# A change to a kernel

A Trainium2 kernel in Tile. Each change is traced through the code before it is run; then its result is given, and at the end why.

## The inputs

From the reference program:

~~~python
D_MODEL = 1024
BATCH = 1
SEQ = 512
DEPTH = 1
GRID_W = 64
CTX_LEN = 256
NORM_EPS = 1e-6
N_MOD = 6
NA_HEADS = 16
NA_HEAD_DIM = 64
NA_WIDTH = NA_HEADS * NA_HEAD_DIM
NA_KH = 8
NA_KW = 16
ROPE_BASE = 10000.0
SSD_WIDTH = 2 * D_MODEL
SSD_HEAD_DIM = 64
SSD_HEADS = SSD_WIDTH // SSD_HEAD_DIM
SSD_GROUPS = 4
SSD_STATE = 128
SSD_CONV = 5
SSD_CHUNK = 128
SSD_XBC = SSD_WIDTH + 2 * SSD_GROUPS * SSD_STATE
N_EXPERTS = 16
EXPERT_FF = 2048
EC_CAPACITY_FACTOR = 2
IN_COLS = 3 * NA_WIDTH + SSD_WIDTH + SSD_XBC + 2 * SSD_HEADS + 2 * D_MODEL
DEPTH_2 = 2
HEAD_DIM = 64
N_HEADS = D_MODEL // HEAD_DIM
N_HEADS_A = N_HEADS // 4
N_HEADS_B = N_HEADS // 4
N_HEADS_C = N_HEADS - N_HEADS_A - N_HEADS_B
WIDTH_A = N_HEADS_A * HEAD_DIM
WIDTH_B = N_HEADS_B * HEAD_DIM
WIDTH_C = N_HEADS_C * HEAD_DIM
DIFF_DIM = HEAD_DIM // 2
ROPE_THETA = 500000.0
ROPE_FRACTION = 4
Q_BLOCK = 128
MOBA_BLOCK = 256
MOBA_TOPK = 3
MOBA_Q_CHUNK = 32
SW_BLOCK = 128
CONV_WIDTH = 3
EPS = 1e-6
def setup_inputs(seed=0):
    out = dict(first_inputs(seed))
    for name, value in second_inputs(seed + 1).items():
        if name != "x":
            out[name + "_2"] = value
    return out
def setup_inputs(seed=0):
    import zlib
    import numpy as np
    out = dict(_drawn_inputs(seed))
    spreads = {}
    factors = {'norm_post_ffn': 7.358,
     'na_rpb': 8.0,
     'ssd_d_skip': 3.347,
     'g_mix_2': 3.477,
     'lambda_k1_2': 4.677,
     'lambda_q2_2': 3.232,
     'lambda_k2_2': 3.15,
     'g_diff_2': 5.768,
     'g_ffn_2': 3.087,
     'conv_b_2': 5.911,
     'g_final_2': 2.839}
    for name, (base, spread) in spreads.items():
        noise = np.random.default_rng([zlib.crc32(name.encode()), seed]).standard_normal(out[name].shape)
        drawn = base * np.exp(spread * noise) if base else spread * noise
        out[name] = jnp.asarray(drawn.astype(out[name].dtype))
    for name, factor in factors.items():
        out[name] = (out[name] * factor).astype(out[name].dtype)
    return out
~~~

## The kernel

This version passes the check below. Parts that the changes do not touch are left out, as marked.

~~~python
import math
from contextlib import ExitStack
import numpy as np
import concourse.bass as bass
import concourse.tile as tile
from concourse import mybir
F32 = mybir.dt.float32
F32R = mybir.dt.float32r
I32 = mybir.dt.int32
AF = mybir.ActivationFunctionType
ALU = mybir.AluOpType
AX = mybir.AxisListType
# ... lines 13 to 49 left out
    for kind, (hd, h) in enumerate(((64, 8), (32, 4))):
# ... lines 51 to 58 left out
    mult = (dist <= 128).astype(int) + (dist % 4 == 0) + (dist % 16 == 0)
# ... lines 60 to 102 left out
class Stream:
    def __init__(self, kb, pool, raw_bufs, pair_bufs, raw_k=4):
        self.kb, self.nc, self.pool, self.raw_k = kb, kb.nc, pool, raw_k
# ... lines 106 to 123 left out
    def add(self, u):
# ... lines 125 to 135 left out
        last = {}
        for i, s in enumerate(u.steps):
            last[s[0]] = i
        u.last = {}
# ... lines 140 to 143 left out
    def pump(self, force=False):
        nc = self.nc
        moved = True
        while moved:
# ... lines 148 to 160 left out
            while (not self.stop and self.pair_i < len(self.pair_q) and self.pair_live < self.pair_max
                   and self.pair_q[self.pair_i][0] < self.raw_i
                   and (force or self.raw_q[self.pair_q[self.pair_i][0]][4] + self.wait <= self.count)):
                ri, k, kn, key, nco, lastk = self.pair_q[self.pair_i]
# ... lines 165 to 169 left out
                src = raw[:, k:k + kn, :nco]
# ... lines 171 to 182 left out
    def low(self):
        if self.rest is None:
            return
        key, eng, src, wh, wl, kn, nco, ri = self.rest
# ... lines 187 to 253 left out
class KB:
    def __init__(self, tc, A, out):
        self.tc, self.nc, self.A, self.out = tc, tc.nc, A, out
        self.ps_es = None
        self.rot = []
    def warm(self, tag, n, after=None):
        ps = self.bank([128, 512], F32, tag, "warm")
# ... lines 261 to 264 left out
    def banks(self, **n):
# ... lines 266 to 269 left out
        self.ps_pool = self.ps_es.enter_context(
            self.tc.tile_pool(name="psum", bufs=1, space=PSUM, reuse_waits="tile"))
    def bank(self, shape, dt, tag, name):
        if tag == "g" and self.rot:
            self.rot.append(self.rot.pop(0))
            tag = self.rot[-1]
        return self.ps_pool.tile(shape, dt, tag=tag, name=name, bufs=self.ps_n[tag])
    def mm3(self, ps, l, lh, r, rh, first, last, skip=False):
        nc = self.nc
        nc.tensor.matmul(ps, l, r, start=first, stop=False, skip_group_check=skip)
        nc.tensor.matmul(ps, l, rh, start=False, stop=False, skip_group_check=skip)
        nc.tensor.matmul(ps, lh, r, start=False, stop=last, skip_group_check=skip)
    def group_b(self, u, c0, acts, n, evac, tag="g", kc=8, k0=0, p0=0):
# ... lines 283 to 293 left out
        ps = {}
# ... lines 295 to 308 left out
    def group_a(self, u, acts, ncols, evac, tag="g", kc=8, p0=0):
# ... lines 310 to 327 left out
        V, w = self.nc.vector, self.nw[h]
# ... lines 329 to 337 left out
    def norm_turn(self, h, tags, between=(), each=None):
        nc = self.nc
        between = list(between)
# ... lines 341 to 390 left out
    def angles(self, pool):
        nc, V = self.nc, self.nc.vector
        self.trig = pool.tile([128, T], F32, name="trig")
        fr = pool.tile([12, 1], F32, name="freq")
        nc.scalar.dma_start(fr, self.A["freq"])
        tl = lambda nm, tag: pool.tile([128, T], F32, tag=tag, bufs=2, name=nm)[:12]
        pi = pool.tile([128, T], I32, tag="tmp", bufs=2, name="posi")[:12]
        nc.scalar.dma_start(pi, bc_rows(self.A["pos"], T, 12))
        a, n, nh, nl = tl("a", "yh"), tl("n", "yh"), tl("nh", "yl"), tl("nl", "yl")
        big = 1.5 * 2.0 ** 23
        V.tensor_copy(a, pi)
        V.tensor_scalar(a, a, fr, None, op0=ALU.mult)
        def rnd(dst, src, scale):
            V.tensor_scalar(dst, src, scale, None, op0=ALU.mult)
            V.tensor_scalar(dst, dst, big, None, op0=ALU.add)
            V.tensor_scalar(dst, dst, -big, None, op0=ALU.add)
        rnd(n, a, 1 / (2 * math.pi))
        rnd(nh, n, 1 / 2048)
        V.scalar_tensor_tensor(nl, nh, -2048.0, n, op0=ALU.mult, op1=ALU.add)
        rest, parts = 2 * math.pi, []
        for bits in (8, 19, 30):
            q = math.floor(rest * 2 ** bits) / 2 ** bits
            parts.append(q)
            rest -= q
        for q in parts + [rest]:
            V.scalar_tensor_tensor(a, nh, -2048.0 * q, a, op0=ALU.mult, op1=ALU.add)
            V.scalar_tensor_tensor(a, nl, -q, a, op0=ALU.mult, op1=ALU.add)
        lim = 3.1415925
        V.tensor_scalar(a, a, lim, -lim, op0=ALU.min, op1=ALU.max)
        V.scalar_tensor_tensor(n, a, -1.0, a, op0=ALU.mult, op1=ALU.min)
        V.tensor_scalar(n, n, math.pi / 2, None, op0=ALU.add)
        nc.scalar.activation(self.trig[32:44], a, AF.Sin)
        nc.scalar.activation(self.trig[:12], n, AF.Sin)
    def rsqrt(self, v, n, pool, bufs=2):
# ... lines 425 to 428 left out
    def rsqrt_ops(self, v, n, pool, bufs=2, tag=None):
        V = self.nc.vector
# ... lines 431 to 476 left out
def first_block(kb, es, after):
    nc, tc, A = kb.nc, kb.tc, kb.A
    V, S, G, P = nc.vector, nc.scalar, nc.gpsimd, nc.tensor
    keep = es.enter_context(tc.tile_pool(name="keep", bufs=1))
    ident = keep.tile([128, 128], F32, name="ident")
    S.dma_start(ident, A["ident"])
    kb.ident = ident
# ... lines 484 to 486 left out
    kb.st = st
    kb.banks(g=2, s=2, t=1, m=2, o=1)
    PS = kb
# ... lines 490 to 530 left out
    for t in (4, 5, 0, 1, 2, 3):
        src = A["x"][128 * t:128 * t + 128] if t < 4 else A["ctx"][128 * (t - 4):128 * (t - 4) + 128]
# ... lines 533 to 565 left out
        ps = PS.bank([128, 512], F32, "gsm"[n % 3], "xTp")
# ... lines 567 to 582 left out
    def modulate(v, src, hi, lo, each):
        def scale(k):
            V.tensor_scalar(src[:, k], src[:, k], gsc[:, v, k:k + 1], shc[:, v, k:k + 1], op0=ALU.mult, op1=ALU.add)
# ... lines 586 to 598 left out
    px = pxx.enter_context(tc.tile_pool(name="px", bufs=1, reuse_waits="tile"))
# ... lines 600 to 605 left out
    def conv(ps, n, ch, acc, first=True, rest=True):
# ... lines 607 to 616 left out
        ps = []
# ... lines 618 to 637 left out
    def dt_ops(t0, nt):
# ... lines 639 to 644 left out
        def turn():
            b["t"] = PS.bank([128, 512], F32, "m", "dtn")[:, :n]
            for t in range(nt):
                P.transpose(b["t"][:, 64 * t:64 * t + 64], dtT[:, 128 * (t0 + t):128 * (t0 + t) + 128], ident[:64, :64])
            tt(th(xr), th(b["t"]), dtb[:, None, :].to_broadcast([128, nt, 64]), op=ALU.add)
# ... lines 650 to 707 left out
    def ctx_states(g):
        xd = {}
        def turn(t):
            ps = PS.bank([128, 512], F32, "tm"[t], "xn")
            for j in range(4):
                P.transpose(ps[:, 128 * j:128 * j + 128], xcs[g][:, j, 128 * t:128 * t + 128], ident)
            for dr in range(2):
                hd = dr * 32 + 8 * g
                xd[dr, t] = pc2.tile([128, 512], F32, tag="xd", bufs=4, name="xd")
                V.tensor_tensor(hv(xd[dr, t]), hv(ps), bch(ddc[:, t, hd:hd + 8]), op=ALU.mult)
# ... lines 718 to 727 left out
    def ada_load2(i):
        ada_t[i] = px.tile([128, 4, 512], F32, tag="aw", bufs=3, name="aw2")
        c0 = 2048 + 2048 * (i // 8)
# ... lines 731 to 772 left out
    kb.rot = ["g", "s"]
# ... lines 774 to 860 left out
    kb.rot = []
# ... lines 862 to 892 left out
    def na_s(i):
# ... lines 894 to 910 left out
        if not b:
# ... lines 912 to 916 left out
            for lo in (False, True):
                for m in range(2):
                    r = slice(64 * m, 64 * m + 64) if lo else slice(0, 128)
                    q, k = e["q"][r, m], e["kl"][r] if lo else e["k"][:, m]
                    P.matmul(u["ps"][m][:, 256:], q[:, T:], k[:, T:], start=False, stop=lo,
                             skip_group_check=True)
# ... lines 923 to 932 left out
            p_ = pv.tile([128, 512], F32, tag="P", bufs=4, name="P")
            view = lambda a: a[:, o:].rearrange("p (a k) -> p a k", a=nb)
            V.tensor_tensor_reduce(out=view(p_), in0=view(u["ps"][s]), in1=mask_ap(n, s, b), scale=-0.125, scalar=3e38,
                                   op0=ALU.add, op1=ALU.min, accum_out=neg)
# ... lines 937 to 961 left out
    def na_pv(i):
# ... lines 963 to 968 left out
        for x in (2, 3, 0, 1):
            for s in range(2):
                c0 = 128 * (n % 2) + 64 * s
# ... lines 972 to 980 left out
                P.matmul(ov, l, pt_[:, 128 * x:128 * x + 128], start=b == 0 and x == 2, stop=x == 1,
                         skip_group_check=True)
# ... lines 983 to 990 left out
    def bc_unit(g):
# ... lines 992 to 1003 left out
        def nat_b():
# ... lines 1005 to 1008 left out
            S.activation(e["bn"], ps, AF.Copy)
# ... lines 1010 to 1012 left out
    def xs_unit(g):
        u = Unit([([(0, A["w_in"][512 * i:512 * i + 512, OXBC + 512 * g:OXBC + 512 * g + 512])], 4) for i in range(2)], 512)
        e = SG[g]
        def ev(j):
            def f(ps):
# ... lines 1018 to 1020 left out
                if j == 3:
                    S.activation(e["xs"], e["xs"], AF.Silu)
# ... lines 1023 to 1026 left out
    def gate_early(n, pool, tag):
        u = Unit([([(0, A["w_in"][512 * i:512 * i + 512, OG + 512 * n:OG + 512 + 512 * n])], 4) for i in range(2)], 512)
        def ev(j):
            def f(ps):
                t_ = pool().tile([128, T], F32, tag=tag, bufs=2, name="gate")
                S.activation(t_, ps, AF.Tanh, scale=0.5)
# ... lines 1033 to 1093 left out
    S.activation(ah, acs[:, 0:4], AF.Copy)
    V.tensor_tensor(al, acs[:, 0:4], ah.bitcast(F32), op=ALU.subtract)
    nv = nat.rearrange("p dg c h -> p c dg h")
    for i, s_ in enumerate((ah.bitcast(F32), al, ah.bitcast(F32), al)):
        V.tensor_copy(nv[:, :, :, 8 * i:8 * i + 8], s_.rearrange("p c (dg h) -> p c dg h", h=8))
    def z_unit(g):
        u = Unit([([(0, A["w_in"][512 * i:512 * i + 512, OZ + 512 * g:OZ + 512 * g + 512])], 4) for i in range(2)], 512)
        e = SG[g]
        def ev(j):
            def f(ps):
                t_ = p2.tile([128, T], F32, tag="th", bufs=2, name="th")
                uu = e["xs"][:, j]
                S.activation(t_, ps, AF.Tanh, scale=0.5)
# ... lines 1107 to 1125 left out
    def ssd_pre(g):
# ... lines 1127 to 1133 left out
        for dr in range(2):
            tp = PS.bank([128, 512], F32, "m", "natT")
            P.transpose(tp[:, :128], nat[:, 4 * dr + g].rearrange("p c h -> p (c h)"), ident)
# ... lines 1137 to 1139 left out
            S.activation(ts, tp[:, :128], AF.Copy)
            V.tensor_scalar(lt, tp[:, :128], sel[:, 16:17], sel[:, 17:18], op0=ALU.mult, op1=ALU.add)
            LR.append((lt, rh))
            def rows(hs, ts=ts, rh=rh):
                for h in hs:
                    S.activation(rh[:, h], ts, AF.Identity, scale=sel[:, h:h + 1], bias=sel[:, 8 + h:9 + h])
            for i in range(4):
                e["rows"].append(lambda i=i, f=rows: f((2 * i, 2 * i + 1)))
        for i in range(8):
            st.defer(RW[0] + RW[1] * i, lambda: e["rows"] and e["rows"].pop(0)())
    def ssd_core(g, fill):
        e = SG[g]
        hd = [dr * 32 + 8 * g for dr in range(2)]
# ... lines 1153 to 1156 left out
        def state_xd(dr, c):
            xd = p2.tile([128, 512], F32, tag="xd", bufs=2, name="xd")
            G.tensor_tensor(hv(xd), hv(xdt[dr][:, c]), bch(dte[:, c, hd[dr]:hd[dr] + 8]), op=ALU.mult)
            pre[dr, c] = xd
        def state_hm(dr, c):
            hm = p2.tile([128, 512], F32, tag="hm", bufs=1, name="hm")
            G.tensor_tensor(hv(hm), hv(hst[dr][c]), bch(cdec[:, c, hd[dr]:hd[dr] + 8]), op=ALU.mult)
            pre["hm"] = hm
        def state(dr, c):
            sp = PS.bank([128, 512], F32, "m", "stp")
            P.matmul(sp, e["bn"][:, 128 * c:128 * c + 128], pre.pop((dr, c)), start=True, stop=True)
            n = c + 1 if dr == 0 else c - 1
            hst[dr][n] = p2.tile([128, 512], F32, tag=f"h{dr}", bufs=2 if dr == 0 else 4, name="h")
            V.tensor_tensor(hst[dr][n], pre.pop("hm"), sp, op=ALU.add)
        state_hm(1, 3)
        for c in (3, 2, 1, 0):
            ps = PS.bank([128, 512], F32, "t", "xn")
            for j in range(4):
                P.transpose(ps[:, 128 * j:128 * j + 128], e["xs"][:, j, 128 * c:128 * c + 128], ident)
            for dr in (1, 0):
                V.tensor_tensor(hv(xdt[dr][:, c]), hv(ps), bch(dtv[:, c, hd[dr]:hd[dr] + 8]), op=ALU.mult)
# ... lines 1178 to 1188 left out
        while e["rows"]:
            e["rows"].pop(0)()
        Y = {}
        def cb(c):
            ps = PS.bank([128, 512], F32, "m", "cb")
            tk = slice(128 * c, 128 * c + 128)
# ... lines 1195 to 1199 left out
        def decay(c, dr):
            for hh in range(2):
# ... lines 1202 to 1205 left out
                S.activation(ps, ps, AF.Relu, scale=-1.0)
                S.activation(m.rearrange("p h l -> p (h l)"), ps, AF.Exp, scale=-1.0)
                V.tensor_tensor(m, m, Y[c]["cb"][:, dr, None, :].to_broadcast([128, 4, 128]), op=ALU.mult)
                Y[c]["m"][dr, hh] = m
        def off(c):
            tt = []
            tk = slice(128 * c, 128 * c + 128)
            for dr in range(2):
# ... lines 1214 to 1216 left out
                V.tensor_tensor(hv(t_), hv(ps), bch(Eac[:, c, hd[dr]:hd[dr] + 8]), op=ALU.mult)
                tt.append(t_)
            G.tensor_tensor(tt[0], tt[0], tt[1], op=ALU.add)
            Y[c]["off"] = tt[0]
        def diag(c, dr):
# ... lines 1222 to 1224 left out
            for h in range(8):
                r0 = 64 * (h % 2)
                P.matmul(y[r0:r0 + 64, 128 * (h // 2):128 * (h // 2) + 128], xdt[dr][:, c, 64 * h:64 * h + 64],
                         Y[c]["m"].get((dr, h // 4))[:, h % 4], start=dr == 0 and h < 2, stop=False, skip_group_check=True)
        def close(c):
            y = Y[c]["y"]
            for j in range(4):
                P.matmul(y[:, 128 * j:128 * j + 128], Y[c]["off"][:, 128 * j:128 * j + 128], ident, start=False, stop=True,
                         skip_group_check=True)
# ... lines 1234 to 1265 left out
    def gate_unit(n, dst, c0):
        u = Unit([([(0, A["w_in"][512 * i:512 * i + 512, c0 + 512 * n:c0 + 512 * n + 512])], 4) for i in range(2)], 512)
# ... lines 1268 to 1300 left out
    kb.banks(g=4, t=2, m=2)
# ... lines 1302 to 1307 left out
    p3b = p3x.enter_context(tc.tile_pool(name="p3b", bufs=1, reuse_waits="tile"))
# ... lines 1309 to 1315 left out
    def load():
        if todo:
            n, k = key = todo.pop(0)
            loads[key] = t_ = p3b.tile([128, T], F32, tag="ld", bufs=4, name="ld")
            (nc.sync if n == "o" and k < 4 else S).dma_start(t_, sp_na[k] if n == "o" else sp_y[k // 4, :, k % 4])
    def split(src, nm, pool):
        hi, lo = (pool.tile([128, T], F32R, tag="act", bufs=16 if pool is not p3b else 22, name=nm + c) for c in "hl")
        S.activation(hi, src, AF.Copy)
        V.tensor_tensor(lo, src, hi.bitcast(F32), op=ALU.subtract)
        return hi, lo
    def o_prep(k):
        if k:
            load()
        oa[k] = split(loads.pop(("o", k)), "o", p3b)
    def y_prep(k):
        load()
        t_ = loads.pop(("y", k))
        V.scalar_tensor_tensor(t_, t_, cols[:, 80 + k:81 + k], RB[:, k // 4], op0=ALU.mult, op1=ALU.mult)
        ya[k] = split(t_, "y", py if k < 8 else p3b)
# ... lines 1335 to 1339 left out
    def col2():
        for p_, j0, dst, b in ((0, 2, sh2, 32), (1, 0, gs2, 40)):
            ps = PS.bank([128, 512], F32, "t", "c2")
            for m in range(4):
                P.transpose(ps[:, 128 * m:128 * m + 128], mod[:, p_, 128 * m:128 * m + 128], ident)
# ... lines 1345 to 1349 left out
        ps = PS.bank([128, 512], F32, "m", "shw")
# ... lines 1351 to 1355 left out
    def branch_unit(w, r0, n, acts, ev):
        u = Unit([([(0, A[w][r0 + 512 * i:r0 + 512 * i + 512, 512 * n:512 * n + 512])], 4) for i in range(2)], 512)
        for j in range(4):
            kb.group_b(u, 128 * j, acts, T, lambda ps, j=j: ev(4 * n + j, ps))
        return st.add(u)
    def out_unit(n):
        u = Unit([([(0, A["w_out"][512 * i:512 * i + 512, 512 * n:512 * n + 512])], 4) for i in range(2)], 512)
        def ev(t):
            def f(ps):
                S.activation(mix[:, t, 512 * n:512 * n + 512], ps, AF.Copy)
# ... lines 1366 to 1373 left out
        V.tensor_tensor(U_[k], U_[k], ps, op=ALU.mult)
    def ev_s(half):
        def f(k, ps):
# ... lines 1377 to 1380 left out
            else:
# ... lines 1382 to 1384 left out
                S.activation(hi, t_, AF.Copy)
# ... lines 1386 to 1406 left out
    py = yx.enter_context(tc.tile_pool(name="py", bufs=1, side="right", reuse_waits="tile"))
# ... lines 1408 to 1423 left out
    px = rx.enter_context(tc.tile_pool(name="px", bufs=1, side="right", reuse_waits="tile"))
# ... lines 1425 to 1458 left out
    def x1_chain(t, us):
        v = pr.tile([128, 3], F32, tag="v3", bufs=2, name="v3")
        n = len(us)
        for i, u in enumerate(us):
            V.tensor_copy(v[:, i:i + 1], late_q.pop(u))
# ... lines 1464 to 1468 left out
        if t is not None:
            for c in range(2 if t == 3 else 1):
                o = slice(512 * c, 512 * c + 512) if t == 3 else slice(0, D)
                V.scalar_tensor_tensor(mix[:, t, o], mix[:, t, o], r[:, n - 1:n], R1[:, o], op0=ALU.mult, op1=ALU.mult)
                (V if t == 3 else G).tensor_tensor(X[:, t, o], X[:, t, o], mix[:, t, o], op=ALU.add)
        return {u: r[:, i:i + 1] for i, u in enumerate(us)}
    def logits(u, r):
        V.scalar_tensor_tensor(aff[:, u], logit[u][:, :16], r, shw, op0=ALU.mult, op1=ALU.add)
    def halves(u, r, pool):
        S.activation(hh[:, u], X[:, u], AF.Copy, scale=r)
        if pool:
            S.activation(mix[:, u], X[:, u], AF.Copy, scale=r)
# ... lines 1481 to 1496 left out
    def router(t):
        hT = [pr.tile([128, 512], F32, tag="hT", bufs=4, name="hT") for _ in range(2)]
        hTs[t] = hT
        for i in range(2):
            ps = PS.bank([128, 512], F32, "t", "hTp")
            for k in range(4):
                P.transpose(ps[:, 128 * k:128 * k + 128], X[:, t, 512 * i + 128 * k:512 * i + 128 * k + 128], ident)
            if i and t != 2:
                V.tensor_copy(hT[i], ps)
            else:
                S.activation(hT[i], ps, AF.Copy)
    def router2(t):
        hT = hTs.pop(t)
# ... lines 1510 to 1513 left out
    r1 = late_q.pop("r1")
# ... lines 1515 to 1520 left out
    V.tensor_reduce(m4, aff, axis=AX.X, op=ALU.max)
    V.tensor_tensor(aff, aff, b16(m4), op=ALU.subtract)
# ... lines 1523 to 1525 left out
    V.tensor_reduce(m4, aff, axis=AX.X, op=ALU.add)
    V.reciprocal(m4, m4)
    V.tensor_tensor(aff, aff, b16(m4), op=ALU.mult)
    wk = pr.tile([128, D], F32, tag="row", bufs=2, name="wk")[:16, :T]
    cum = pr.tile([128, D], F32, tag="row", bufs=2, name="cum")[:16, :T]
    ps = PS.bank([128, 512], F32, "t", "affT")
    for t in range(4):
        P.transpose(ps[:16, 128 * t:128 * t + 128], aff[:, t], ident)
# ... lines 1534 to 1536 left out
        V.max(out=m8, in_=wk)
        V.match_replace(out=wk, in_to_replace=m8, in_values=wk, imm_value=-1.0)
        if i >= WR[0]:
            kb.warm("m", WR[1], m8)
    V.tensor_scalar(wk, wk, 0.0, None, op0=ALU.is_lt)
    V.tensor_tensor_scan(cum, wk, wk, 0.0, op0=ALU.add, op1=ALU.bypass)
    V.tensor_tensor(cum, cum, wk, op=ALU.mult)
    slot = pm.tile([128, 4, 16], F32, name="slot")
    ps = PS.bank([128, 512], F32, "t", "slT")
    for t in range(4):
        P.transpose(ps[:, 16 * t:16 * t + 16], cum[:, 128 * t:128 * t + 128], ident[:16, :16])
    V.tensor_scalar(slot.rearrange("p t e -> p (t e)"), ps[:, :64], -1.0, None, op0=ALU.add)
    rows.close()
    ux.close()
    one.close()
    wx.close()
    kb.px, kb.X, kb.HA, kb.HB = px, X, HA, HB
    kb.gcols = px.tile([128, 32], F32, name="gcols")
    ex.run(X, R3, hh, hl, aff, slot, after)
    def done():
        ex.right.close()
# ... lines 1558 to 1564 stand in the diff
        self.kb, self.gs, self.sh = kb, gs, sh
        self.pools = []
        self.queue = []
        self.next = 0
        self.tiles = {}
        self.free = [i for i in (0, 2, 1, 3, 4) for _ in range(NTILES[i])]
# ... lines 1571 to 1594 stand in the diff
                break
# ... lines 1596 to 1607 stand in the diff
        i = self.home.pop(key)
        self.free.append(i)
        self.pump()
    def run(self, X, R3, hh, hl, aff, slot, after):
        kb, ident = self.kb, self.kb.ident
        nc, tc, A = kb.nc, kb.tc, kb.A
        V, S, G, P = nc.vector, nc.scalar, nc.gpsimd, nc.tensor
        ws = ExitStack()
        self.pools = [ws.enter_context(tc.tile_pool(name=f"xw{i}", bufs=1, reuse_waits="tile")) for i in range(3)]
        kb.banks(ga=2, up=2, t=1, d=2, m=1)
        pe = self.right.enter_context(tc.tile_pool(name="pe", bufs=1, side="right", reuse_waits="tile"))
        iota = pe.tile([128, 64], F32, name="iota")
# ... lines 1620 to 1622 left out
        self.pools += [first.enter_context(tc.tile_pool(name=f"xw{i}", bufs=1, reuse_waits="tile")) for i in (3, 4)]
        self.pump()
        xe, GT, gates, acts, down = {}, {}, {}, {}, {}
        def one_hot(g):
            hot[g] = pe.tile([128, 4, 4, 64], F32R, tag="hot", bufs=1, name="hot")
            for t in range(4):
                V.tensor_tensor(hot[g][:, t], slot[:, t, 4 * g:4 * g + 4, None].to_broadcast([128, 4, 64]),
                                iota[:, None, :].to_broadcast([128, 4, 64]), op=ALU.is_equal)
        def gather(g, q=None, ks=range(4)):
            if g not in xe:
                xe[g] = [(py if g % 2 else pe).tile([128, 4, 256], F32, tag=f"xe{i}", bufs=1, name="xe") for i in range(2)]
            x = xe[g]
            e0, ne = (4 * g, 4) if q is None else (4 * g + 2 * q, 2)
            sl = slice(64 * (e0 - 4 * g), 64 * (e0 - 4 * g) + 64 * ne)
            for k2 in ks:
                ps = kb.bank([128, 512], F32, "m" if k2 % 2 else "t", "gx")
                for kk in range(2):
                    k = 2 * k2 + kk
                    for t in range(4):
                        r = hot[g][:, t, e0 - 4 * g:e0 - 4 * g + ne]
                        o = ps[:, 256 * kk:256 * kk + 64 * ne]
                        P.matmul(o, hh[:, t, 128 * k:128 * k + 128], r, start=t == 0, stop=False, skip_group_check=True)
                        P.matmul(o, hl[:, t, 128 * k:128 * k + 128], r, start=False, stop=t == 3, skip_group_check=True)
                for kk in range(2):
                    k = 2 * k2 + kk
                    a, b = self.gs[:, k:k + 1], self.sh[:, k:k + 1]
                    o = ps[:, 256 * kk:256 * kk + 64 * ne]
                    if k2 % 2:
                        V.tensor_scalar(x[1][:, 2 * (k2 // 2) + kk, sl], o, a, b, op0=ALU.mult, op1=ALU.add)
                    else:
                        S.activation(x[0][:, 2 * (k2 // 2) + kk, sl], o, AF.Identity, scale=a, bias=b)
        def pair_prep(p):
            h2 = hot[p // 2][:, :, 2 * (p % 2):2 * (p % 2) + 2].bitcast(F32)
            ps = kb.bank([128, 512], F32, "t", "GTp")
            for t in range(4):
                P.transpose(ps[:, 128 * t:128 * t + 128], h2[:, t], ident)
            GT[p] = pe.tile([128, 512], F32R, tag="GT", bufs=2, name="GT")
            S.activation(GT[p], ps, AF.Copy)
            ps = kb.bank([128, 512], F32, "m", "gcol")
            for t in range(4):
                P.matmul(ps[:, :16], h2[:, t], aff[:, t], start=t == 0, stop=t == 3)
# ... lines 1664 to 1715 stand in the diff
            S.activation(hi, down[h], AF.Copy, scale=gates[p])
            V.scalar_tensor_tensor(lo, down[h], gates[p], hi.bitcast(F32), op0=ALU.mult, op1=ALU.subtract)
            acts["y", p, h] = hi, lo
        def scatter(p, h, tags=("t", "m")):
            hi, lo = acts.pop(("y", p, h))
            for t in range(4):
                ps = kb.bank([128, 512], F32, tags[t % len(tags)], "sc")
                P.matmul(ps, GT[p][:, 128 * t:128 * t + 128], hi, start=True, stop=False)
                P.matmul(ps, GT[p][:, 128 * t:128 * t + 128], lo, start=False, stop=True)
                o = Y[:, t, 512 * h:512 * h + 512]
                if p == 0:
                    S.activation(o, ps, AF.Copy)
                else:
                    V.tensor_tensor(o, o, ps, op=ALU.add)
                if p == 7:
                    tmp = py.tile([128, 512], F32, tag="tmp", bufs=2, name="tmp")
                    S.activation(tmp, o, AF.Square, accum_out=v8[:, h, t:t + 1])
# ... lines 1733 to 1765 stand in the diff
                v20 = py.tile([128, 6, 4], F32, name="v20")
                v8, w8, v4, w4 = v20[:, 0:2], v20[:, 2:4], v20[:, 4], v20[:, 5]
                gv = py.tile([128, 512], F32, tag="tmp", bufs=2, name="gv")[:32, :128]
                S.dma_start(gv, A["gvec"])
                selr = py.tile([128, T], F32, name="selr").rearrange("p (a b c) -> p a b c", a=2, b=2)
                for i in range(2):
                    S.dma_start(selr[32 * i:32 * i + 12], A["selr"])
                sc = py.tile([128, 400], F32, name="lscr")
                nr, lv = sc[:, 0:2], sc[:, 8:264].rearrange("p (a b c) -> p a b c", a=2, b=4)
                pr = sc[:, 264:392].rearrange("p (a b c) -> p a b c", a=2, b=2)
# ... lines 1776 to 1783 stand in the diff
        kb.norm_new(0)
        rs = {}
        def r_ops(h):
            t = slice(2 * h, 2 * h + 2)
            y, ops = kb.rsqrt_ops(v4[:, t], 2, py)
            for i in range(2):
                rs[2 * h + i] = y[:, i:i + 1]
            return [lambda: V.tensor_tensor(v4[:, t], v8[:, 0, t], v8[:, 1, t], op=ALU.add),
                    lambda: V.tensor_scalar(v4[:, t], v4[:, t], 1.0 / D, EPS, op0=ALU.mult, op1=ALU.add)] + ops
        def x2(t):
            for c in range(2):
                o = slice(512 * c, 512 * c + 512)
                V.scalar_tensor_tensor(X[:, t, o], Y[:, t, o], rs[t], X[:, t, o], op0=ALU.mult, op1=ALU.add)
                kb.norm_half(t, c, py.tile([128, 512], F32, tag="tmp", bufs=2, name="tmp"))
# ... lines 1798 to 1805 left out
        kb.norm_turn(0, ("ga", "up"))
# ... lines 1807 to 1809 left out
        kb.moe_rest = kb.norm_fin(1)
DFF = 2816
QA, KA, VA, QB, KB_, VB, QC, KC, VC = 0, 256, 512, 768, 1024, 1280, 1536, 2048, 2560
def second_block(kb, es):
    nc, tc, A, ident = kb.nc, kb.tc, kb.A, kb.ident
    V, S, G, P = nc.vector, nc.scalar, nc.gpsimd, nc.tensor
    PS = kb
# ... lines 1817 to 1823 left out
    def unit(parts, r0=0, nk=8):
        raws = []
        for i in range(0, nk, 2):
            n = min(2, nk - i)
            pcs, o = [], 0
            for a, c0, w in parts:
                pcs.append((o, a[r0 + 128 * i:r0 + 128 * (i + n), c0:c0 + w]))
                o += w
            raws.append((pcs, n))
        return Unit(raws, sum(p_[2] for p_ in parts))
    def v_unit(parts, dst, hook=None):
        u = unit(parts)
        for t in range(4):
            def ev(ps, t=t):
                S.activation(dst[t], ps, AF.Copy)
# ... lines 1839 to 1845 left out
    def add_group(u, chunks, acts, t, n, hook=None, p0=0):
# ... lines 1847 to 1851 left out
        kb.group_a(u, lambda k: tuple(v[:, 128 * t:128 * t + 128] for v in acts(chunks[k])), 512, ev, kc=len(chunks), p0=p0)
    def last_unit(w, chunks, acts, hook):
        u = Unit([r for n in range(2) for r in chunk_raws(w, chunks, n)], 512)
        for t in range(4):
            for n in range(2):
                add_group(u, chunks, acts, t, n, hook, len(u.raws) // 2 * n)
        return st.add(u)
    def add_unit(w, chunks, n, acts, hook=None):
        u = Unit(chunk_raws(w, chunks, n), 512)
        for t in range(4):
            add_group(u, chunks, acts, t, n, hook)
# ... lines 1863 to 1871 left out
    for kind in range(2):
        for i in range(2):
            trig.append(PS.bank([128, 512], F32, "dtdm"[2 * kind + i], "trg"))
            P.matmul(trig[-1], kb.tmp[0][32 * i:32 * i + 12, kind, i], kb.trig[32 * i:32 * i + 12], start=True, stop=True)
    yield
    for kind in range(2):
        S.activation(rope[:, kind, 0], trig[2 * kind], AF.Identity, bias=kb.tmp[2][:, kind:kind + 1])
        S.activation(rope[:, kind, 1], trig[2 * kind + 1], AF.Copy)
# ... lines 1880 to 1885 left out
    kb.banks(g=2, s=3, m=2, o=1)
# ... lines 1887 to 1897 left out
        V.tensor_reduce(sm, pr, axis=AX.X, op=ALU.add)
# ... lines 1899 to 1914 left out
    def conv_turn(vt):
        ps = PS.bank([128, 512], F32, "m", "ccT")
        for a in range(2):
            P.transpose(ps[:, 88 * a:88 * a + 88], vt[:, a], ident[:88, :88])
        V.tensor_copy(cc.rearrange("p a c -> p (a c)"), ps[:, :176])
    def attention(L, vab, uv):
        kb.rot = []
# ... lines 1922 to 1935 left out
        def halves(kind):
            if kind != "a":
                return [(m, slice(64 * m, 64 * m + 64), slice(64 - 64 * m, 128 - 64 * m)) for m in range(2)]
            return [(m, slice(64 * s + 32 * m, 64 * s + 32 * m + 32), slice(64 * s + 32 - 32 * m, 64 * s + 64 - 32 * m))
                    for s in range(2) for m in range(2)]
        def qk_unit(p, q0, k0):
# ... lines 1942 to 1952 left out
            def ev_k(n):
                def f(ps):
# ... lines 1955 to 1959 left out
                    def split():
                        for m in range(2):
                            S.activation(k[:, m], v, AF.Copy)
                        eng.tensor_tensor(kl, v, k[:, 0].bitcast(F32), op=ALU.subtract)
                    def twice():
                        for m, r, o in halves(kind):
                            S.activation(k[o, m], v[r], AF.Copy)
# ... lines 1967 to 1969 left out
            def ev_q(n):
                def f(ps):
# ... lines 1972 to 1975 left out
                    def split():
                        if kind == "a":
                            for m in range(2):
                                S.activation(q[:, m], v, AF.Copy)
                        for m, r, o in halves(kind):
                            if kind != "a":
                                S.activation(q[r, m], v[r], AF.Copy)
# ... lines 1983 to 2007 left out
        seq = [(n, i, s) for n, (kind, _) in enumerate(pairs) for i in range(4) for s in ((0, 1) if kind == "a" else (None,))]
        Hs, O = {}, {}
        def step_s(x):
# ... lines 2011 to 2013 left out
            t = slice(128 * i, 128 * i + 128)
            b = slice(64 * s, 64 * s + 64) if kind == "a" else slice(0, 128)
            for m in range(2):
                ps = PS.bank([128, 512], F32, "s", "S")[:, :nk]
                P.matmul(ps, e["q"][b, m, t], e["k"][b, m, :nk], start=True, stop=False)
                h["ps"].append(ps)
            for m in range(2):
                r = slice(64 * s + 32 * m, 64 * s + 32 * m + 32) if kind == "a" else slice(64 * m, 64 * m + 64)
# ... lines 2022 to 2024 left out
        def step_soft(x):
# ... lines 2026 to 2029 left out
            scale = (32 if kind == "a" else 64) ** -0.5
            h["p"] = []
            h["sm"] = sm = pa.tile([128, 2], F32, tag="sm", bufs=3, name="sm")
            for m in range(2):
                neg = pa.tile([128, 1], F32, tag="neg", bufs=4, name="neg")
                p_ = pa.tile([128, T], F32, tag="P", bufs=4, name="P")[:, :nk]
                V.tensor_tensor_reduce(out=p_, in0=h["ps"][m], in1=strip, scale=-scale, scalar=3e38, op0=ALU.add,
                                       op1=ALU.min, accum_out=neg)
                S.activation(p_, p_, AF.Exp, bias=neg, scale=-1.0, accum_out=sm[:, m:m + 1])
                h["p"].append(p_)
            del h["ps"]
        def step_norm(x):
            n, i, s = seq[x]
            h = Hs[x]
            sm = h.pop("sm")
            r = pa.tile([128, 2], F32, tag="r", bufs=2, name="r")
            V.reciprocal(r, sm)
            if s is None:
                for m, p_ in enumerate(h["p"]):
# ... lines 2049 to 2055 left out
        def step_t(x):
# ... lines 2057 to 2059 left out
            for m, p_ in enumerate(h["p"]):
                ps = PS.bank([128, 512], F32, "m", "PTp")
                for k in range(i + 1):
                    P.transpose(ps[:, 128 * k:128 * k + 128], p_[:, 128 * k:128 * k + 128], ident)
                pt = pa.tile([128, T], F32, tag="PT", bufs=2, name="PT")
                if (m if s is None else s) == 0:
                    S.activation(pt[:, :nk], ps[:, :nk], AF.Copy)
                else:
                    V.tensor_copy(pt[:, :nk], ps[:, :nk])
                h["pt"].append(pt)
            del h["p"]
        def step_pv(x):
            n, i, s = seq[x]
            kind, ch = pairs[n]
            h = Hs.pop(x)
            if i == 0 and not s:
                O[n] = PS.bank([128, 512], F32, "o", "O")
            vt, c0 = (vc, 128 * (ch - 4)) if kind == "c" else (vab, 128 * ch)
            for k in range(i + 1):
                for m, pt in enumerate(h["pt"]):
                    hd = m if s is None else s
                    P.matmul(O[n][64 * hd:64 * hd + 64, 128 * i:128 * i + 128], vt[k][:, c0 + 64 * hd:c0 + 64 * hd + 64],
                             pt[:, 128 * k:128 * k + 128], start=i == 0 and k == 0, stop=k == i, skip_group_check=True)
            if i == 3 and s != 0:
                return n
        def split(n, o):
            hi, lo = o_chunk(pairs[n][1])
            S.activation(hi, o, AF.Copy)
            V.tensor_tensor(lo, o, hi.bitcast(F32), op=ALU.subtract)
        def close(n):
            o = O.pop(n)
# ... lines 2091 to 2095 left out
            S.activation(ot, o, AF.Copy)
# ... lines 2097 to 2114 left out
            def turn():
                ps = PS.bank([128, 512], F32, "m", "yb")
                for t in range(4):
                    P.transpose(ps[:, 128 * t:128 * t + 128], h["rb"][:, 128 * t:128 * t + 128], ident)
                V.scalar_tensor_tensor(ot, ot, gd[:, L:L + 1], ps, op0=ALU.mult, op1=ALU.mult)
                split(n, ot)
            return [var, spread, turn]
# ... lines 2122 to 2125 left out
        for x in range(NS + 3):
# ... lines 2127 to 2138 left out
            if 3 <= x:
# ... lines 2140 to 2149 left out
                elif late:
                    late.pop(0)()
# ... lines 2152 to 2165 left out
    def mlp(L):
        pf = gf = None
        WU, WD = A["w_up_2"][L], A["w_down_2"][L]
        hid = {}
        def final(h):
# ... lines 2171 to 2173 left out
            for t in ((0, 1), (3, 2))[h]:
# ... lines 2175 to 2177 left out
                for i in range(n):
                    c = slice(i * D // n, (i + 1) * D // n)
                    if t == 2:
                        S.activation(o, X[:, t], AF.Copy, scale=rt)
# ... lines 2182 to 2195 left out
        def junk():
            return pf.tile([128, T], F32, tag="ga", bufs=4, name="junk")
        def conv(ps, ch, acc):
            S.activation(acc, ps, AF.Identity, scale=cc[:, 2, ch:ch + 1], bias=cc[:, 3, ch:ch + 1])
# ... lines 2200 to 2202 left out
        def up_unit(n):
            u = unit([(WU, 256 * n, 256), (WU, DFF + 256 * n, 256)])
            g = {}
            def ev_g(j):
                def f(ps):
                    g[j] = pf.tile([128, T], F32, tag="ga", bufs=4, name="ga")
                    conv(ps, 2 * n + j, g[j])
                    st.defer(HS, lambda: S.activation(g[j], g[j], AF.Silu))
                return f
            def ev_v(j):
                def f(ps):
# ... lines 2214 to 2216 left out
                    def split():
                        hi = pf.tile([128, T], F32R, tag="hid", bufs=30, name="hidh")
                        lo = pf.tile([128, T], F32R, tag="hid", bufs=30, name="hidl")
                        S.activation(hi, v, AF.Copy)
                        V.tensor_tensor(lo, v, hi.bitcast(F32), op=ALU.subtract)
                        hid[2 * n + j] = hi, lo
# ... lines 2223 to 2227 left out
            else:
                for c0, ev in groups:
                    kb.group_b(u, c0, kb.act_h, T, ev)
# ... lines 2231 to 2233 left out
        def h_chunk(k):
            return hid[k]
# ... lines 2236 to 2272 left out
def kernel(**inputs):
# ... lines 2274 to 2283 left out
    with tile.TileContext(nc) as tc, ExitStack() as es:
        es.enter_context(tc.manual_schedule())
        kb = KB(tc, aps, out)
        second = second_block(kb, es)
        first_block(kb, es, lambda: next(second))
# ... lines 2289 to 2293 left out
~~~

## The check

Each version is built for the chip and then run in the instruction-level simulator with its race detector on. The run must end, and the outputs must be finite and agree with the reference within bounds. A version can fail by a data race, a semaphore race, a deadlock, NaN or inf, wrong values, a read of memory that it has not written, or a refusal by the build. The simulator fills memory that was never written with NaN and refuses most reads of bytes that still belong to an earlier tile. Tile gives a tile its slot at its first write; tiles of one tag take their slots in the order in which the code first writes them, while other ready work may be reordered; a deadlock over slots is found when the kernel is built.

## Change 1, to the kernel above

~~~diff
--- before.py
+++ after.py
@@ -1558,7 +1558,6 @@
         mx.close()
     kb.moe_done = done
     es.callback(lambda: rx.close())
-LASTX = 3
 NTILES = (2, 5, 2, 4, 3)
 class Experts:
     def __init__(self, kb, gs, sh):
@@ -1571,24 +1570,28 @@
         self.home = {}
         self.right = ExitStack()
         A = kb.A
-        for s in range(33):
-            p, f = divmod(s, 4)
+        def wide(p, w):
+            for k in range(8):
+                for e in range(2):
+                    self.queue.append(((p, w, k, e), A[w][2 * p + e, 128 * k:128 * k + 128]))
+        def deep(p, js):
+            for j in js:
+                for e in range(2):
+                    self.queue.append(((p, "w_down", j, e), A["w_down"][2 * p + e, 256 * j:256 * j + 256].rearrange(
+                        "(p r) d -> p (r d)", r=2)))
+        for p in range(9):
             if p < 8:
-                for w in ("w_gate", "w_up"):
-                    for h in range(2):
-                        for e in range(2):
-                            self.queue.append(((p, f, w, h, e), A[w][2 * p + e, 512 * h:512 * h + 512,
-                                                                     512 * f:512 * f + 512]))
-            if s:
-                p, f = divmod(s - 1, 4)
-                for h in range(2):
-                    for e in range(2):
-                        self.queue.append(((p, f, "w_down", h, e), A["w_down"][
-                            2 * p + e, 512 * f:512 * f + 512, 512 * h:512 * h + 512]))
+                wide(p, "w_gate")
+            if p:
+                deep(p - 1, range(4))
+            if p < 8:
+                wide(p, "w_up")
+            if p:
+                deep(p - 1, range(4, 8))
     def pump(self):
         while self.next < len(self.queue):
             key, src = self.queue[self.next]
-            if 4 * key[0] + key[1] + (key[2] == "w_down") > LASTX:
+            if self.next >= 32:
                 self.free = [i for i in self.free if i < 3]
             m = 2 if self.next == len(self.queue) - 2 else 1
             if len(self.free) < m:
@@ -1596,12 +1599,15 @@
             new = []
             for key, src in self.queue[self.next:self.next + m]:
                 i = self.home[key] = self.free.pop(0)
-                t = self.tiles[key] = self.pools[i].tile([128, 4, 512], F32, tag="xw", bufs=NTILES[i], name="xw")
-                new.append((t, src.rearrange("(k p) f -> p k f", p=128)))
-            for j in range(m):
-                k = slice(4 * j // m, 4 * (j + 1) // m)
+                t = self.tiles[key] = self.pools[i].tile([128, 2048], F32, tag="xw", bufs=NTILES[i], name="xw")
+                new.append((t, src))
+            for h in range(m):
                 for t, src in new:
-                    self.kb.nc.sync.dma_start(t[:, k], src[:, k])
+                    if m == 1:
+                        self.kb.nc.sync.dma_start(t, src)
+                    else:
+                        t, src = (v.rearrange("p (r d) -> p r d", r=2)[:, :, 512 * h:512 * h + 512] for v in (t, src))
+                        self.kb.nc.sync.dma_start(t, src)
             self.next += m
     def drop(self, key):
         del self.tiles[key]
@@ -1664,52 +1670,60 @@
             gates[p] = pe.tile([128, 1], F32, tag="gcol", bufs=2, name="gcol")
             for e in range(2):
                 V.tensor_copy(gates[p][64 * e:64 * e + 64], ps[64 * e:64 * e + 64, 2 * p + e:2 * p + e + 1])
-        def hidden(p, f, between=None):
-            ps = {}
-            for w, tag in (("w_gate", "ga"), ("w_up", "up")):
-                ps[w] = kb.bank([128, 512], F32, tag, tag)
-                for h in range(2):
-                    for k in range(4):
-                        for e in range(2):
-                            c0 = 64 * (2 * (p % 2) + e)
-                            c = 4 * h + k
-                            P.matmul(ps[w][64 * e:64 * e + 64], xe[p // 2][c // 2 % 2][:, 2 * (c // 4) + c % 2, c0:c0 + 64],
-                                     self.tiles[p, f, w, h, e][:, k], start=h == 0 and k == 0, stop=h == 1 and k == 3,
-                                     skip_group_check=True)
+        def hidden(p, w, between=None):
+            ps = [kb.bank([128, 512], F32, "ga" if c < 2 else "up", "hd") for c in range(4)]
+            for k in range(8):
+                for c in range(4):
                     for e in range(2):
-                        self.drop((p, f, w, h, e))
-                    if between:
-                        between = between()
-            a = pe.tile([128, 512], F32, tag="hid", bufs=2, name="hid")
-            S.activation(a, ps["w_gate"], AF.Silu)
-            V.tensor_tensor(a, a, ps["w_up"], op=ALU.mult)
-            acts[p, f] = a
-        def turn(p, f):
-            a = acts.pop((p, f))
-            tp = kb.bank([128, 512], F32, "t", "hidT")
-            for k in range(4):
-                P.transpose(tp[:, 128 * k:128 * k + 128], a[:, 128 * k:128 * k + 128], ident)
-            b = pe.tile([128, 512], F32, tag="hidT", bufs=2, name="hidT")
-            V.tensor_copy(b, tp)
-            return b
-        def back(p, f):
-            b = turn(p, f)
-            for h in range(2):
-                if f == 0:
-                    down[h] = kb.bank([128, 512], F32, "d", "down")
-                for k in range(4):
-                    if k == 2 and h and (p, f) == (7, 3):
-                        scatter(p, 0, ("ga", "up", "t", "m"))
-                    for e in range(2):
-                        P.matmul(down[h][64 * e:64 * e + 64], b[:, 128 * k + 64 * e:128 * k + 64 * e + 64],
-                                 self.tiles[p, f, "w_down", h, e][:, k], start=f == 0 and k == 0, stop=f == 3 and k == 3,
+                        c0 = 64 * (2 * (p % 2) + e)
+                        P.matmul(ps[c][64 * e:64 * e + 64], xe[p // 2][k // 2 % 2][:, 2 * (k // 4) + k % 2, c0:c0 + 64],
+                                 self.tiles[p, w, k, e][:, 512 * c:512 * c + 512], start=k == 0, stop=k == 7,
                                  skip_group_check=True)
                 for e in range(2):
-                    self.drop((p, f, "w_down", h, e))
-                if p == 7 and f == 3:
-                    scale(p, h)
-                    if h:
-                        scatter(p, h, ("ga", "up", "t", "m"))
+                    self.drop((p, w, k, e))
+                if between and k == 3:
+                    between()
+            for c in range(4):
+                if w == "w_gate":
+                    acts[p, c] = pe.tile([128, 512], F32, tag="hid", bufs=4, name="hid")
+                    S.activation(acts[p, c], ps[c], AF.Silu)
+                else:
+                    V.tensor_tensor(acts[p, c], acts[p, c], ps[c], op=ALU.mult)
+        def turn(p):
+            b = []
+            for c in range(4):
+                a = acts.pop((p, c)).rearrange("q (j f r) -> q j r f", j=2, r=2)
+                tp = kb.bank([128, 512], F32, "tm"[c % 2], "hidT")
+                for k in range(4):
+                    P.transpose(tp[:, 128 * k:128 * k + 128], a[:, k // 2, k % 2], ident)
+                b.append(py.tile([128, 512], F32, tag="hidT", bufs=4, name="hidT"))
+                if c % 2:
+                    S.activation(b[c], tp, AF.Copy)
+                else:
+                    V.tensor_copy(b[c], tp)
+            acts[p] = b
+        def back(p, js):
+            if js[0] == 0:
+                for h in range(2):
+                    down[h] = kb.bank([128, 512], F32, "d", "down")
+            for j in js:
+                last = p == 7 and j == 7
+                order = [(r, h) for r in range(2) for h in range(2)] if not last else [(r, h) for h in range(2) for r in range(2)]
+                for n, (r, h) in enumerate(order):
+                    b = acts[p][j // 2][:, 256 * (j % 2) + 128 * r:256 * (j % 2) + 128 * r + 128]
+                    for e in range(2):
+                        w = self.tiles[p, "w_down", j, e]
+                        P.matmul(down[h][64 * e:64 * e + 64], b[:, 64 * e:64 * e + 64],
+                                 w[:, 1024 * r + 512 * h:1024 * r + 512 * h + 512], start=j == 0 and r == 0,
+                                 stop=j == 7 and r == 1, skip_group_check=True)
+                    if last and n % 2:
+                        scale(p, h)
+                    if last and n == 2:
+                        scatter(p, 0, ("ga", "up", "t", "m"))
+                if last:
+                    scatter(p, 1, ("ga", "up", "t", "m"))
+                for e in range(2):
+                    self.drop((p, "w_down", j, e))
         def scale(p, h):
             hi = py.tile([128, 512], F32R, tag="yh", bufs=2, name="yh")
             lo = py.tile([128, 512], F32R, tag="yl", bufs=2, name="yl")
@@ -1733,33 +1747,28 @@
                     G.tensor_tensor(o, o, R3[:, 512 * h:512 * h + 512], op=ALU.mult)
         one_hot(0)
         gather(0, 0, (0, 1))
-        for s in range(33):
-            p, f = divmod(s, 4)
+        for p in range(9):
             if p < 8:
-                hidden(p, f, (lambda: gather(0, 0, (2, 3))) if s == 0 else None)
-            if s == 0:
-                pair_prep(0)
-            if s == LASTX + 2:
+                hidden(p, "w_gate", (lambda: gather(0, 0, (2, 3))) if p == 0 else None)
+            if p == 0:
+                gather(0, 1)
+            if p > 1:
+                for h in range(2):
+                    scatter(p - 2, h)
+            if p < 8:
+                pair_prep(p)
+                if p % 2 and p < 7:
+                    one_hot((p + 1) // 2)
+            if p:
+                back(p - 1, range(4))
+            if p == 1:
                 ps = kb.bank([128, 512], F32, "m", "gvT")
                 P.transpose(ps[:, :32], gv, ident[:32, :32])
                 V.tensor_copy(kb.gcols, ps[:, :32])
-            if s == 2:
-                gather(0, 1)
-            if f == 1 and p % 2 and p < 7:
-                one_hot((p + 1) // 2)
-            if f == 3 and p < 7:
-                pair_prep(p + 1)
-                if p % 2:
-                    gather((p + 1) // 2)
-            if f == 2 and 0 < p:
-                for h in range(2):
-                    scatter(p - 1, h)
-            if 1 <= s < 33:
-                back(*divmod(s - 1, 4))
-                if f == 0 and p < 8:
-                    for h in range(2):
-                        scale(p - 1, h)
-            if s == LASTX:
+                kb.angles(py)
+            if p < 8:
+                hidden(p, "w_up")
+            if p == 0:
                 first.close()
                 py = self.right.enter_context(tc.tile_pool(name="py", bufs=1, side="right", reuse_waits="tile"))
                 Y = py.tile([128, 4, D], F32, name="Y")
@@ -1776,8 +1785,15 @@
                 S.dma_start(nr, A["norope"])
                 S.dma_start(sc[:, 8:264], bc_rows(A["lamv"], 256))
                 kb.tmp = selr, sc, nr, lv, pr, sc[:, 392:396].rearrange("p (a b) -> p a b", a=2)
-            if s == LASTX + 3:
-                kb.angles(py)
+            if p:
+                back(p - 1, range(4, 8))
+                if p < 8:
+                    for h in range(2):
+                        scale(p - 1, h)
+            if p < 8:
+                turn(p)
+            if p % 2 and p < 7:
+                gather((p + 1) // 2)
         ws.close()
         after()
         after()
~~~

### Trace

1. The diff, in order.
   - `LASTX` goes; `NTILES` stays (2, 5, 2, 4, 3).
   - The queue becomes `wide` (16 tiles of one 128-row slab, 2048 columns) and `deep` (tiles of 256 rows, folded two per partition).
   - `pump` drops pools 3 and 4 at `self.next >= 32`; tiles become [128, 2048], tag `xw`; the last two tiles load in column halves.
   - `hidden` uses four banks (`ga` 2, `up` 2), with `hid` bufs 4 in `pe`.
   - `turn` transposes a strided view into `hidT` bufs 4, now in `py`.
   - `back` accumulates `down` (tag `d`) over j 0..7.
   - The loop runs p = 0..8 and moves `gather`, `pair_prep`, `one_hot`, `scatter`, `scale`, `angles` and the `py` opening.

2. Shapes. `A[w][2 * p + e, 128 * k:128 * k + 128]` is [128, 2048] and k = 0..7 covers 1024 rows. `deep` takes 256 rows for j = 0..7, which covers 2048 rows of 1024. Folded by `"(p r) d -> p (r d)"`, partition p holds rows 2p and 2p+1, contiguous in DRAM. Each tile is 8192 bytes, as [128, 4, 512] was. The SBUF side keeps partitions in dim 0.

3. Are tiles consumed in queue order? Queue: gate(p), down(p-1, 0..3), up(p), down(p-1, 4..7). The loop calls `hidden(p, "w_gate")`, `back(p - 1, range(4))`, `hidden(p, "w_up")`, `back(p - 1, range(4, 8))`. Inside, k (or j) is outer and drops run over e, like the queue. At p = 8 only the two down halves remain, and `back` takes them. The order matches on every trip.

4. Slots. The first pump loads 16 tiles, gate(0). Each drop frees one slot, so after gate(0) all of 16..31, up(0), are issued. From 32 on, entries 3 and 4 are filtered, so pools 0..2 give 9 slots. After `hidden(0, "w_up")`, queue entries 32..40 are loaded and nothing from pools 3 or 4 is still due a read, so `first.close()` cuts off no reader. Later, at most 2 tiles are needed before a drop against 9 ahead. Length is 8·32 + 8·16 = 384. At next = 382 two free slots are required; earlier entries do not depend on 382, and at worst all nine are free before it is needed. No KeyError and no slot cycle.

5. Last pair. `for h in range(m)` writes columns 512h..512h+511 of both r. The generator rebinds `t, src` from the untouched list `new`, so h = 1 starts from the full views. Both halves cover all 2048 columns. The readers use `1024 * r + 512 * h`, with h outer, and Tile orders them after their DMA.

6. `hidden`: does the k index match `xe`? `gather` puts k = 2·k2+kk in `x[k2 % 2][:, 2 * (k2 // 2) + kk]`. The reader takes `[k // 2 % 2][:, 2 * (k // 4) + k % 2]`: k = 5 gives tile 0, row 3, and k2 = 2, kk = 1 gives the same. The first `gather(0, 0, (0, 1))` writes k 0..3; `between()` after k == 3 writes k 4..7 before their read. `gather(0, 1)` for pair 1 is in the p = 0 trip, ahead of p = 1.

7. Accumulation flags. Each of four banks gets start at k = 0, once for partitions 0-63 and once for 64-127. The Trainium skill's PSUM page says a starting matmul clears bits over the bank times the written 32-partition quadrants, so the e halves do not erase one another, and interleaving across c crosses banks only. `down[0]` and `down[1]` are separate banks too, start at j = 0, r = 0 and stop at j = 7, r = 1. Sound.

8. Is the permutation consistent? In `"q (j f r) -> q j r f"`, chunk c column 256j'+2f+r goes to block k = 2j'+r, row f. `back` reads `256 * (j % 2) + 128 * r`, which is block 2(j%2)+r of chunk j // 2, against `w` partition f, offset 1024r: row 256j+2f+r. For j = 5, r = 1, f = 3 both sides name 1287. The step of 2 floats stays along the partition and is legal. Values agree.

9. Lifetimes of `hid` and `hidT`. Four `hid` tiles run from gate(p) through the up multiply to `turn(p)`; gate(p+1) writes the next four afterwards. `turn(p)` follows `back(p - 1, range(4, 8))`, the last reader of the former `hidT`. `turn(0)` comes after `py` opens. `acts[p]`, `acts[p, c]` and `acts["y", p, h]` are distinct keys.

10. `GT` and `gates`, bufs 2. Trip p scatters p-2, then `pair_prep(p)` makes GT[p]; p-1 and p are live. `scale(p - 1)` closes gates[p-1] before trip p+1. `yh`/`yl`: scatter(p-2) empties both before `scale(p - 1)`; at p = 8 scatter(6) precedes scale(7). Within bounds.

11. `hot`, bufs 1. hot[0] serves pairs 0 and 1; `one_hot(1)` stands after `pair_prep(1)`; `gather(1)` ends trip 1. Trips 3 and 5 repeat this. `xe`: g = 2 reuses the slots of g = 0, last read in trip 1; g = 3 those of g = 1, last read in trip 3.

12. `down` across trips. `back(p - 1, range(4))` opens two banks, `range(4, 8)` finishes them, `scale` reads them, and trip p+1 opens new ones. In the last block, n = 1 scales h = 0, n = 2 scatters it, n = 3 scales h = 1, and scatter follows. `ga`/`up` are free then.

13. `angles` and `gvT` at p = 1: `gv` holds tag `tmp` from p = 0; `pi` takes the second slot. `a`, `n`, `nh`, `nl` use `yh`/`yl` before scale(0) at the end of the same trip. No live tile is blocked. `scatter` for pair 0 copies into `Y` in trip 2 before any add.

14. Space. `pe`: `hid` +4096, `hidT` -4096, zero. `py` printed: Y 16384, hidT 8192, xe 8192, yh, yl, tmp 12288, trig 2048, selr 2048, sc 1600, v20 96, small columns: about 50.9 KB. Closing pools 3 and 4 releases 7·8192 = 57344. That fits. After `ws.close()`, `after()` may open pools beside a `py` 8192 bytes larger; those lines are left out and the total cannot be formed, though 72 KiB is released there.

15. Weighing. The riskiest new access is the folded down-projection read, closed by matching `(j f r)` with `(p r)` in step 8; the early close of `first` is closed by the `>= 32` filter in step 4. Nothing printed leads to a fault; residual doubt is space during `after()`. The forecast is that the version passes.

Verdict before the run: it passes the check (chance of passing: 80 in 100).

### Result

The version passed the check. It also gave the right result on a Trainium2 chip.

## Why change 1 passed

A near version deadlocked:

~~~text
DeadlockException: Deadlock detected!
Tile a_10569 (needed by I-10573, InstTensorCopy from kernel.py::401) is waiting for a slot of tag 'yh' of pool 'py' (bufs=2); all of that tag's slots are held by yh_10447, yh_10451.
Tile sc_10711 (needed by I-10712, InstMatmult from kernel.py::1737) is waiting for a slot of tag 't' of pool 'psum' (bufs=1); all of that tag's slots are held by sc_10703.
Tile xw_10760 (needed by I-10761, InstDMACopy from kernel.py::1607) is waiting for a slot of tag 'xw' (without tag= or offset=, a tile's tag is its name) of pool 'xw0' (bufs=2); all of that tag's slots are held by xw_10645, xw_10693.
[cut]
~~~

From that version to this one:

~~~diff
--- before.py
+++ after.py
@@ -1762,4 +1762,9 @@
             if p:
                 back(p - 1, range(4))
+            if p == 1:
+                ps = kb.bank([128, 512], F32, "m", "gvT")
+                P.transpose(ps[:, :32], gv, ident[:32, :32])
+                V.tensor_copy(kb.gcols, ps[:, :32])
+                kb.angles(py)
             if p < 8:
                 hidden(p, "w_up")
@@ -1790,9 +1795,4 @@
             if p % 2 and p < 7:
                 gather((p + 1) // 2)
-            if p == 1:
-                ps = kb.bank([128, 512], F32, "m", "gvT")
-                P.transpose(ps[:, :32], gv, ident[:32, :32])
-                V.tensor_copy(kb.gcols, ps[:, :32])
-                kb.angles(py)
         ws.close()
         after()
~~~

The call `kb.angles(py)` could most easily have broken. In `angles`, `a` and `n` use tag `yh`, and `nh` and `nl` use tag `yl`, of pool `py`. `scale` uses the same tags, each with bufs=2. Here `angles` runs in trip p = 1 right after `back(p - 1, range(4))`, before the first `scale`, so all four slots are unused. Its last reads, the two `AF.Sin` activations, precede the `scale(0, h)` writes in code order.

The near version called it at the end of trip 1, after `scale(0, 0)` and `scale(0, 1)`. These had filled both `yh` slots, which the message names as yh_10447 and yh_10451. Their last readers are the matmuls of `scatter(0, h)` in trip 2, later in the code. `a_10569` therefore waits on them.

Likely the circle closes through the queues: `V.tensor_copy(a, pi)` holds VectorE, and the sines that depend on it hold ScalarE. ScalarE also copies the first scatter banks out with `S.activation(o, ps, AF.Copy)`. So sc_10703 keeps tag `t`, sc_10711 waits, and the xw load waits behind. The message lists these waits but does not print the queue links.

The trace in hindsight. The trace closed the real risk in step 13: `a`, `n`, `nh`, `nl` take `yh` and `yl` "before scale(0) at the end of the same trip". Step 10 supplies the other half, that `scatter(p-2)` empties both tags before the next `scale`. Step 15 instead ranked the folded down-projection read as riskiest and left this placement out. The recounts hold: 9 remaining slots, queue length 384, row 1287, `py` printed parts 50848 bytes, 57344 released. Step 14 rested on left-out lines for space during `after()`; the pass settles that doubt.

To carry over. When a helper that borrows a loop's pool tags is moved within that loop, check that the tag's slots are not held by tiles whose last readers come later in the code than the helper.
